# A change to a kernel

A Trainium2 kernel in Tile. Each change is traced through the code before it is run; then its result is given, and at the end why.

## The inputs

From the reference program:

~~~python
D_MODEL = 1024
BATCH = 1
SEQ = 512
DEPTH = 1
D_MIX = 2 * D_MODEL
D_POOL = D_MIX // 2
D_MLSTM = D_MIX - D_POOL
POOL_WINDOWS = (2, 4, 8, 16)
N_POOL_GROUPS = len(POOL_WINDOWS)
POOL_GROUP_DIM = D_POOL // N_POOL_GROUPS
N_HEADS = 4
HEAD_DIM = D_MLSTM // N_HEADS
QKV_BLOCK = 4
N_QKV_BLOCKS = D_MLSTM // QKV_BLOCK
CONV_WIDTH = 5
CHUNK = 128
N_DIRS = 2
EPS = 1e-6
NEG_INF = -1e30
DEPTH_2 = 2
N_MIXERS = 2
HEAD_DIM_2 = 64
ROPE_THETA = 10000.0
NORM_EPS = 1e-6
NSA_HEADS = 16
NSA_KV_HEADS = 4
CMP_LEN = 32
CMP_STRIDE = 16
CMP_HIDDEN = 256
SLC_LEN = 64
SLC_TOPK = 16
WIN_LEN = 512
FORCE_BONUS = 1e4
SLC_Q_CHUNK = 16
NSA_IN_DIM = NSA_HEADS * HEAD_DIM_2 + 6 * NSA_KV_HEADS * HEAD_DIM_2 + 3 * NSA_HEADS
SWA_HEADS = 16
SWA_KV_HEADS = 2
SWA_WINDOW = 128
SWA_IN_DIM = SWA_HEADS * HEAD_DIM_2 + 2 * SWA_KV_HEADS * HEAD_DIM_2
Q_BLOCK = 128
D_FF = 2816
CONV_WIDTH_2 = 3
N_A = (DEPTH_2 + 1) // 2
N_B = DEPTH_2 // 2
_drawn_inputs = setup_inputs
def setup_inputs(seed=0):
    out = dict(first_inputs(seed))
    for name, value in second_inputs(seed + 1).items():
        if name != "x":
            out[name + "_2"] = value
    return out
def setup_inputs(seed=0):
    import zlib
    import numpy as np
    out = dict(_drawn_inputs(seed))
    spreads = {}
    factors = {'conv_b': 3.187,
     'nsa_cmp_pe_2': 6.799,
     'nsa_gate_b_2': 3.787,
     'swa_b_qkv_2': 2.982,
     'swa_sinks_2': 59.28,
     'swa_b_o_2': 23.921,
     'ffn_conv_b_2': 3.977,
     'norm_mix_2': 6.056,
     'norm_ffn_2': 2.712,
     'norm_final_2': 7.768}
    for name, (base, spread) in spreads.items():
        noise = np.random.default_rng([zlib.crc32(name.encode()), seed]).standard_normal(out[name].shape)
        drawn = base * np.exp(spread * noise) if base else spread * noise
        out[name] = __import__('jax').numpy.asarray(drawn.astype(out[name].dtype))
    for name, factor in factors.items():
        out[name] = (out[name] * factor).astype(out[name].dtype)
    return out
~~~

## The kernel

This version passes the check below. Parts that the changes do not touch are left out, as marked.

~~~python
from contextlib import ExitStack
import numpy as np
import concourse.bacc as bacc
import concourse.bass as bass
import concourse.tile as tile
from concourse import mybir
from concourse.bass_utils import run_bass_kernel_spmd
from concourse.masks import make_identity
F32 = mybir.dt.float32
F32R = mybir.dt.float32r
BF16 = mybir.dt.bfloat16
I32 = mybir.dt.int32
AF = mybir.ActivationFunctionType
OP = mybir.AluOpType
AX = mybir.AxisListType.X
PSUM = bass.MemoryType.PSUM
D = 1024
T = 512
NT = 4
KC = 8
DFF = 2816
NF = DFF // 128
SEGS = ((0, 8), (8, 8), (16, 6))
EPS = 1e-6
NEG = -1e30
POOL_WINDOWS = (2, 4, 8, 16)
class Model:
    def __init__(self, ctx, tc, a, out, stop=None):
        self.ctx, self.tc, self.nc, self.a, self.out = ctx, tc, tc.nc, a, out
        nc = tc.nc
        self.uid = 0
        self.rot_ps = 0
        self.wpool = False
        con = self.con = ctx.enter_context(tc.tile_pool(name="con", bufs=1))
        self.per = ctx.enter_context(tc.tile_pool(name="per", bufs=1))
        self.wp = ctx.enter_context(tc.tile_pool(name="wp", bufs=1))
        self.ps = ctx.enter_context(tc.tile_pool(name="ps", bufs=1, space=PSUM))
        self.H = self.per.tile([128, KC, T], F32, name="H")
        self.first_loads()
        self.ident = con.tile([128, 128], F32, name="ident")
        make_identity(nc, self.ident)
        self.identb = con.tile([128, 128], BF16, name="identb")
        make_identity(nc, self.identb)
        self.ones = con.tile([128, 1], F32, name="ones")
        nc.gpsimd.memset(self.ones, 1.0)
    def first_loads(self):
        nc, a = self.nc, self.a
        vec = self.con.tile([128, a["vecs"].shape[1]], F32, name="vec")
        nc.scalar.dma_start(vec, a["vecs"])
        nc.sync.dma_start(self.H[:, 0:1, :], a["xT"][:, 0:1, :])
        self.first = self.unit(a["w_in"], 0)
        for k0, k1 in ((1, 2), (2, 4), (4, 6), (6, 8)):
            nc.sync.dma_start(self.H[:, k0:k1, :], a["xT"][:, k0:k1, :])
        self.vec, self.voff = vec, VOFF
    def v(self, name, i=0, n=1):
        o = self.voff[name][0] + i
        return self.vec[:, o:o + n]
    def n(self, s):
        self.uid += 1
        return f"{s}{self.uid}"
    def psum(self, tag, bufs, shape=(128, 512)):
        return self.ps.tile(list(shape), F32, name=self.n(tag), tag=tag, bufs=bufs)
    def mm_ps(self, shape=(128, 512)):
        return self.psum("mm", 2, shape)
    def tp_ps(self, shape=(128, 512)):
        return self.psum("tp", 2, shape)
    def s_ps(self, shape=(128, 512)):
        return self.psum("S", 3, shape)
    def o_ps(self, shape=(128, 512)):
        return self.psum("po", 1, shape)
    def wide_ps(self, shape=(128, 512)):
        self.rot_ps = (self.rot_ps + 1) % 6
        return (self.mm_ps, self.s_ps, self.s_ps, self.mm_ps, self.s_ps, self.o_ps)[self.rot_ps](shape)
    def raw(self, dram, i, cols=1024):
        r = self.wp.tile([128, 1024], F32, name=self.n("wr"), tag="wr", bufs=3)
        self.nc.sync.dma_start(r[:, :cols], dram[i])
        return r
    def unit(self, dram, i, cols=1024):
        nc = self.nc
        r = self.raw(dram, i, cols)
        h = self.wp.tile([128, 1024], F32R, name=self.n("wh"), tag="wh", bufs=3)
        l = self.wp.tile([128, 1024], F32R, name=self.n("wl"), tag="wl", bufs=3)
        nc.scalar.copy(h[:, :cols], r[:, :cols])
        (nc.gpsimd if self.wpool else nc.vector).tensor_tensor(l[:, :cols], r[:, :cols], h[:, :cols], op=OP.subtract)
        return h, l
    def mm3(self, ps, wh, wl, xh, xl, first, last):
        mm = self.nc.tensor.matmul
        mm(ps, wh, xh, start=first, stop=False)
        mm(ps, wh, xl, start=False, stop=False)
        mm(ps, wl, xh, start=False, stop=last)
    def linear(self, dram, i, xh, xl, nk=KC, m=128, wide=False, pre=None, n=T):
        wh, wl = pre or self.unit(dram, i, nk * m)
        ps = self.wide_ps() if wide else self.mm_ps()
        for k in range(nk):
            c = slice(k * m, (k + 1) * m)
            self.mm3(ps[:m, :n], wh[:, c], wl[:, c], xh[k], xl[k], k == 0, k == nk - 1)
        return ps
    def split(self, src, pool, tag, bufs, shape=(128, 512), scale=None):
        nc = self.nc
        h = pool.tile(list(shape), F32R, name=self.n(tag + "h"), tag=tag + "h", bufs=bufs)
        l = pool.tile(list(shape), F32R, name=self.n(tag + "l"), tag=tag + "l", bufs=bufs)
        self.split_into(h, l, src, scale)
        return h, l
    def split_into(self, h, l, src, scale=None):
        nc = self.nc
        if scale is None:
            nc.scalar.copy(h, src)
            nc.vector.tensor_tensor(l, src, h, op=OP.subtract)
        else:
            nc.scalar.activation(h, src, AF.Copy, scale=scale)
            nc.vector.scalar_tensor_tensor(l, src, scale, h, op0=OP.mult, op1=OP.subtract)
    def newton(self, var, n):
        nc, V = self.nc, self.nc.vector
        t = lambda s, d=F32: self.con.tile([128, n], d, name=self.n(s), tag=s, bufs=2)
        yi, y, hv, q = t("nwi", I32), t("nwy"), t("nwh"), t("nwq")
        V.tensor_single_scalar(yi, var.bitcast(I32), 1, op=OP.logical_shift_right)
        V.tensor_scalar(y.bitcast(I32), yi, -1, 0x5F3759DF, op0=OP.mult, op1=OP.add)
        V.tensor_scalar(hv, var, -0.5, None, op0=OP.mult)
        for it in range(3):
            V.tensor_tensor(q, y, y, op=OP.mult)
            V.tensor_tensor(q, q, hv, op=OP.mult)
            V.scalar_tensor_tensor(y, q, 1.5, y, op0=OP.add, op1=OP.mult)
        return y
    def colsum(self, acc):
        ps = self.tp_ps([128, NT])
        for j in range(NT):
            self.nc.tensor.matmul(ps[:, j:j + 1], acc[:, j * 128:(j + 1) * 128], self.ones,
                                  start=True, stop=True)
        return ps
    def bcast(self, col, out):
        ps = self.tp_ps()
        for j in range(NT):
            self.nc.tensor.matmul(ps[:, j * 128:(j + 1) * 128],
                                  col[:, j:j + 1].to_broadcast([128, 128]), self.ident,
                                  start=True, stop=True)
        self.nc.scalar.copy(out, ps)
    def rstd(self, acc):
        ps = self.colsum(acc)
        var = self.con.tile([128, NT], F32, name=self.n("var"), tag="var", bufs=2)
        self.nc.vector.tensor_scalar(var, ps, 1.0 / D, EPS, op0=OP.mult, op1=OP.add)
        return self.newton(var, NT)
    def xin(self, k, gain):
        nc = self.nc
        h = self.per.tile([128, T], F32R, name=self.n("xh"), tag="xh", bufs=KC)
        l = self.per.tile([128, T], F32R, name=self.n("xl"), tag="xl", bufs=KC)
        self.split_into(h, l, self.H[:, k, :], gain)
        return h, l
    def accsq(self, k, acc, scale=None):
        nc = self.nc
        dst = self.per.tile([128, T], F32, name=self.n("sq"), tag="sq", bufs=3)
        acc = dst if k == 0 else acc
        if scale is None:
            nc.scalar.activation(dst, self.H[:, k, :], AF.Square)
        else:
            nc.scalar.activation(dst, self.H[:, k, :], AF.Square, scale=scale)
        if k:
            e = nc.vector if k == KC - 1 else nc.gpsimd
            e.tensor_tensor(acc, acc, dst, op=OP.add)
        return acc
    def norm_x(self, gname):
        xs = [self.xin(k, self.v(gname, k)) for k in range(KC)]
        return [x[0] for x in xs], [x[1] for x in xs]
    def norm_r(self):
        acc = None
        for k in range(KC):
            acc = self.accsq(k, acc)
        y = self.rstd(acc)
        rb = self.per.tile([128, T], F32, name=self.n("rb"), tag="rb", bufs=1)
        self.bcast(y, rb)
        return rb
    def first_block(self):
        tc, nc, a = self.tc, self.nc, self.a
        V, G, S, PE = nc.vector, nc.gpsimd, nc.scalar, nc.tensor
        with ExitStack() as ctx:
            lp = ctx.enter_context(tc.tile_pool(name="l0", bufs=1))
            mxp = lp.tile([128, KC, T + 4], F32, name="mxp")
            cc = lp.tile([128, KC, T], F32, name="cc")
# ... lines 178 to 180 left out
            gp_ = l0g.enter_context(tc.tile_pool(name="l0g", bufs=1))
# ... lines 182 to 185 left out
            weff = gp_.tile([128, 16, 100], F32, name="weff")
            G.memset(weff, 0.0)
            for m in range(KC):
                ps = pre[m] if m < 2 else self.linear(a["w_in"], m, xh, xl, wide=True)
                V.tensor_tensor(mxp[:, m, 2:T + 2], ps, rb, op=OP.mult)
                acc = gp_.tile([128, T], F32, name=self.n("cv"), tag="cv", bufs=2)
# ... lines 192 to 206 left out
            with tc.tile_pool(name="l0a", bufs=1) as pp:
                self.pool_mixer(pp, xh, xl, rb)
            with tc.tile_pool(name="l0b", bufs=1) as hp:
                self.mlstm(hp, mxp, cc, xh, xl, rb)
    def fold_gates(self, gp_, weff):
        nc, a = self.nc, self.a
        V = nc.vector
        wg = gp_.tile([128, 24, 4, 16], F32, name="wg")
        co = gp_.tile([128, 24, 4], F32, name="co")
# ... lines 216 to 225 left out
    def gates(self, lp, pp, gps):
        nc = self.nc
        V, G, S, PE = nc.vector, nc.gpsimd, nc.scalar, nc.tensor
        t = lambda s: pp.tile([36, T], F32, name=s)
# ... lines 230 to 233 left out
        S.activation(ex, ex, AF.Exp, scale=-1.0)
        S.activation(ex, ex, AF.Ln, bias=1.0)
# ... lines 236 to 246 left out
        nmh = lp.tile([36, T], F32R, name="nmh")
        nml = lp.tile([36, T], F32R, name="nml")
        S.activation(nmh, M, AF.Copy, scale=-1.0)
        V.scalar_tensor_tensor(nml, M, -1.0, nmh, op0=OP.mult, op1=OP.subtract)
        identr = lp.tile([36, 36], F32R, name="identr")
# ... lines 252 to 257 left out
        gcol = lp.tile([128, NT, 36], F32, name="gcol")
        ecol = lp.tile([128, NT, 36], F32, name="ecol")
# ... lines 260 to 262 left out
    def pool_mixer(self, pp, xh, xl, rb):
        nc, a = self.nc, self.a
        V, G, S, PE = nc.vector, nc.gpsimd, nc.scalar, nc.tensor
        W = T + 16
        pinv = pp.tile([128, 4, 16], F32, name="pinv")
# ... lines 268 to 271 left out
        for g, w in enumerate(POOL_WINDOWS):
# ... lines 273 to 275 left out
            for i in range(2):
                ps = self.linear(a["w_in"], 8 + 4 * g + i, xh, xl, wide=True)
                up = pp.tile([128, W], F32, name=self.n("up"), tag="up", bufs=2)
# ... lines 279 to 282 left out
                for st in range(g + 1):
                    n = pp.tile([128, W], F32, name=self.n("sw"), tag="sw", bufs=3)
# ... lines 285 to 299 left out
            for i in range(2):
                m = 2 * g + i
                ps = self.linear(a["w_in"], 8 + 4 * g + 2 + i, xh, xl, wide=True)
                z = pp.tile([128, T], F32, name=self.n("pz"), tag="pz", bufs=3)
# ... lines 304 to 316 left out
    def mlstm(self, hp, mxp, cc, xh, xl, rb):
        nc, a = self.nc, self.a
        V, G, S, PE = nc.vector, nc.gpsimd, nc.scalar, nc.tensor
        gcol, ecol, nmh, nml, identr = self.gate_tiles
        ST = {}
        def qk(hd):
# ... lines 323 to 340 left out
            vh = hp.tile([128, NT, 258], F32R, name=self.n("vh"), tag="vh", bufs=2)
            vl = hp.tile([128, NT, 258], F32R, name=self.n("vl"), tag="vl", bufs=2)
# ... lines 343 to 353 left out
            mb = hp.tile([128, 2, T], F32, name=self.n("mb"), tag="mb", bufs=1)
# ... lines 355 to 362 left out
        def scores(hd):
            qh, ql, kh, kl, vh, vl, mb = ST[hd]
            P = {}
            for i in range(NT):
# ... lines 367 to 370 left out
                for d in range(2):
                    t0, t1 = (128 * i, T) if d == 0 else (0, 128 * (i + 1))
                    w = t1 - t0
                    e = hp.tile([128, T], F32, name=self.n("e"), tag="e", bufs=4)
# ... lines 375 to 381 left out
                    ph = hp.tile([128, w], F32R, name=self.n("ph"), tag=f"ph{d}{i}", bufs=1)
                    pl = hp.tile([128, w], F32R, name=self.n("pl"), tag=f"pl{d}{i}", bufs=1)
# ... lines 384 to 386 left out
        def values(hd, P):
            qh, ql, kh, kl, vh, vl, mb = ST[hd]
            mv = hp.tile([128, NT, 2], F32, name=self.n("mv"), tag="mv", bufs=2)
            hs = hp.tile([128, NT, 256], F32, name=self.n("hs"), tag="hs", bufs=1)
            for j in range(NT):
                num = []
                rd = hp.tile([128, 2], F32, name=self.n("rd"), tag="rd", bufs=2)
# ... lines 394 to 408 left out
                st = hp.tile([128, 6], F32, name=self.n("st"), tag="st", bufs=2)
# ... lines 410 to 412 left out
        def tail(hd, hs, mv):
            var = hp.tile([128, NT], F32, name=self.n("lv"), tag="lv", bufs=2)
# ... lines 415 to 426 left out
        def mz(m):
            ps = self.linear(a["w_in"], 24 + m, xh, xl)
            V.tensor_tensor(mxp[:, m, 2:T + 2], ps, rb, op=OP.mult)
        def silu(ms):
            for m in ms:
                z = mxp[:, m, 2:T + 2]
                self.tc.keep_in_program_order(S.activation(z, z, AF.Silu))
        qk(0)
        for hd in range(4):
            P = scores(hd)
# ... lines 437 to 455 left out
    def mm3h(self, ps, lh, ll, rh, rl, first, last):
        mm = self.nc.tensor.matmul
        mm(ps, lh, rh, start=first, stop=False)
        mm(ps, lh, rl, start=False, stop=False)
        mm(ps, ll, rh, start=False, stop=last)
    def mid_norm_x(self):
        V = self.nc.vector
        gg = self.con.tile([128, KC], F32, name="gg")
        V.tensor_tensor(gg, self.v("norm_out_g", 0, KC), self.v("norm_mix0", 0, KC), op=OP.mult)
        xh, xl = [], []
        for k in range(KC):
            h, l = self.xin(k, gg[:, k:k + 1])
            xh.append(h)
            xl.append(l)
        return xh, xl
    def mid_norm_r(self):
        V = self.nc.vector
        a1 = a2 = None
        for k in range(KC):
            a1 = self.accsq(k, a1)
            a2 = self.accsq(k, a2, self.v("norm_out_g", k))
        y1 = self.rstd(a1)
        ps = self.colsum(a2)
        v2 = self.con.tile([128, NT], F32, name="v2")
        V.tensor_tensor(v2, y1, y1, op=OP.mult)
        V.tensor_tensor(v2, v2, ps, op=OP.mult)
        V.tensor_scalar(v2, v2, 1.0 / D, EPS, op0=OP.mult, op1=OP.add)
        y2 = self.newton(v2, NT)
        V.tensor_tensor(y2, y2, y1, op=OP.mult)
        rb = self.per.tile([128, T], F32, name=self.n("rb"), tag="rb", bufs=1)
        self.bcast(y2, rb)
        return rb, y1
    def rot_half(self, pool, src):
        r = self.per.tile([128, T], F32, name=self.n("rot"), tag="sq", bufs=3)
        for b in range(4):
            self.nc.sync.dma_start(r[32 * b:32 * b + 32], src[32 * (b ^ 1):32 * (b ^ 1) + 32])
        return r
    def rope(self, pool, ps, cs, out, bias=None):
        V, G, S = self.nc.vector, self.nc.gpsimd, self.nc.scalar
        x = self.per.tile([128, T], F32, name=self.n("sq"), tag="sq", bufs=3)
        if bias is None:
            S.copy(x, ps)
        else:
            S.activation(x, ps, AF.Identity, bias=bias)
            ps = x
        r = self.rot_half(pool, x)
        G.tensor_tensor(r, r, cs[1], op=OP.mult)
        V.tensor_tensor(out, ps, cs[0], op=OP.mult)
        V.tensor_tensor(out, out, r, op=OP.add)
    def dup_k(self, kh, kl, kf, gp):
        V, S = self.nc.vector, self.nc.scalar
        s = slice(64 * gp, 64 * gp + 64)
        o = slice(64 - 64 * gp, 128 - 64 * gp)
        S.activation(kh[s], kf[s], AF.Copy, scale=0.125)
        V.scalar_tensor_tensor(kl[s], kf[s], 0.125, kh[s], op0=OP.mult, op1=OP.subtract)
        S.copy(kh[o], kh[s])
        S.copy(kl[o], kl[s])
    def stack_q(self, pool, qf, par, bufs):
        V, S = self.nc.vector, self.nc.scalar
        qs = pool.tile([128, T], F32R, name=self.n("qs"), tag="qs", bufs=bufs)
        s = slice(64 * par, 64 * par + 64)
        o = slice(64 - 64 * par, 128 - 64 * par)
        S.copy(qs[s], qf[s])
        V.tensor_tensor(qs[o], qf[s], qs[s], op=OP.subtract)
        return qs
    def stack_pair(self, pool, qf, bufs, lbufs):
        nc = self.nc
        a, b = [pool.tile([128, T], F32R, name=self.n("qs"), tag="qs", bufs=bufs) for _ in range(2)]
        lo = pool.tile([128, T], F32R, name=self.n("ql"), tag="ql", bufs=lbufs)
        self.split_into(a, lo, qf)
        for o, i in ((b[64:128], a[64:128]), (b[0:64], lo[64:128]), (a[64:128], lo[0:64])):
            nc.sync.dma_start(o.bitcast(F32), i.bitcast(F32))
        return [a, b]
    def v_nat(self, pool, vT, tag, bufs):
        nc = self.nc
        ps = self.tp_ps([128, NT, 2, 64])
        for j in range(NT):
            nc.tensor.transpose(ps[:, j], vT[:, j * 128:(j + 1) * 128], self.ident)
        v = pool.tile([128, NT, 2, 128], F32R, name=self.n(tag), tag=tag, bufs=bufs)
        self.split_into(v[:, :, :, 0:64], v[:, :, :, 64:128], ps)
        return v
    def attn_consts(self, pool):
        nc = self.nc
        G = nc.gpsimd
        self.caus = pool.tile([128, 128], BF16, name="caus")
        G.memset(self.caus, 0.0)
        G.affine_select(self.caus, self.caus, pattern=[[-1, 128]], base=0, channel_multiplier=1,
                        compare_op=OP.is_ge, fill=NEG)
    def pt_bank(self, pool, srcs):
        ps = self.tp_ps([128, 2, 2, 128])
        for x in range(2):
            for h in range(2):
                self.nc.tensor.transpose(ps[:, x, h, :], srcs[x][h], self.ident)
        return self.split(ps, pool, "pt", 3, shape=(128, 2, 2, 128))
    def pv(self, o, v, ph, pl, first, last):
        self.nc.tensor.matmul(o, v, ph, start=first, stop=False)
        self.nc.tensor.matmul(o, v, pl, start=False, stop=last)
    def o_evac(self, pool, po, oh, ol, jp, cp=None):
        nc = self.nc
        V, S = nc.vector, nc.scalar
        c = slice(256 * jp, 256 * jp + 256)
        t = pool.tile([128, 2, 128], F32, name=self.n("ot"), tag="ot", bufs=2)
        lo, hi = slice(0, 64), slice(64, 128)
        S.copy(t[lo], po[hi, :, 0, :])
        S.copy(t[hi], po[lo, :, 1, :])
        V.tensor_tensor(t[lo], po[lo, :, 0, :], t[lo], op=OP.add)
        V.tensor_tensor(t[hi], po[hi, :, 1, :], t[hi], op=OP.add)
        t = t.rearrange("p j q -> p (j q)")
        if cp is not None:
            V.tensor_tensor(t, cp[:, c], t, op=OP.add)
        self.split_into(oh[:, c], ol[:, c], t)
    def nsa(self):
        tc, nc, a = self.tc, self.nc, self.a
        V, G, S, PE = nc.vector, nc.gpsimd, nc.scalar, nc.tensor
        with tc.tile_pool(name="nsa", bufs=1) as ap:
            self.attn_consts(ap)
            cos = ap.tile([128, T], F32, name="cos")
            sin = ap.tile([128, T], F32, name="sin")
            bd = ap.tile([128, 4, 64], F32, name="bd")
            vbd = ap.tile([64, 4, 128], F32, name="vbd")
            gn = ap.tile([128, NT, 48], F32, name="gn")
            cmb = ap.tile([128, NT, 32], F32, name="cmb")
            rm = ap.tile([128, NT, 2], F32, name="rm")
            G.memset(bd, 0.0)
            G.memset(vbd, 0.0)
            G.memset(cmb, 0.0)
            G.affine_select(cmb, cmb, pattern=[[128, NT], [-16, 32]], base=-31, channel_multiplier=1,
# ... lines 583 to 589 left out
            X = {}
            pre = [self.linear(a["nsa_w"], i, xh, xl, wide=True) for i in range(2)]
# ... lines 592 to 595 left out
            pe = ap.tile([128, 2, 32], F32, name="pe")
            nc.scalar.dma_start(pe, a["cmp_pe"])
            w2 = ap.tile([128, 2, 2, 128], F32, name="w2", tag="pth", bufs=3)
            nc.scalar.dma_start(w2, a["cmp_w2"])
            K, VV, Q, O = {}, {}, {}, {}
            def kproj(hf, wide=False):
                for b in range(2):
                    ps = self.linear(a["nsa_w"], 4 + 8 * hf + b, xh, xl, wide=wide)
                    kf = ap.tile([128, T], F32, name=self.n("kf"), tag="kf", bufs=2)
                    self.rope(ap, ps, cs, kf)
                    for gp in range(2):
                        if b == 0:
                            K[2 * hf + gp] = [ap.tile([128, 2, T], F32R, name=self.n("kd"), tag=x, bufs=2)
                                              for x in ("kdh", "kdl")]
                        kh, kl = K[2 * hf + gp]
                        self.dup_k(kh[:, b], kl[:, b], kf, gp)
            def vproj(hf, wide=False):
                for b in range(2):
                    ps = self.linear(a["nsa_w"], 6 + 8 * hf + b, xh, xl, wide=wide)
                    vT = ap.tile([128, T], F32, name=self.n("vT"), tag="kf", bufs=2)
                    V.tensor_tensor(vT, ps, rb, op=OP.mult)
                    VV[b, hf] = self.v_nat(ap, vT, f"vn{b}", 1)
            def qproj(p, wide=False):
                g = p // 2
                ps = self.linear(a["nsa_w"], 8 + 8 * (p // 4) + p % 4, xh, xl, wide=wide)
                qf = ap.tile([128, T], F32, name=self.n("qf"), tag="kf", bufs=2)
                self.rope(ap, ps, cs, qf)
                q = [self.stack_q(ap, qf, par, 6) for par in range(2)]
                Q[p] = [q, qf]
            def cprobs(p):
                Q[p][1] = self.cmp_probs(ap, p, Q[p][1], bd, gn, cmb, rm)
            def cvals(p):
                Q[p][1] = self.cmp_vals(ap, p, Q[p][1], vbd)
            def att(fill):
                steps = [(p, j) for p in range(8) for j in range(NT)]
                P = {}
# ... lines 632 to 635 left out
                for n, (p, j) in enumerate(steps):
# ... lines 637 to 640 left out
                    if j == 0:
                        if p < 5:
                            oh = ap.tile([128, T], F32R, name=self.n("oh"), tag="oh", bufs=5)
                            ol = ap.tile([128, T], F32R, name=self.n("ol"), tag="ol", bufs=5)
                        else:
                            oh = self.per.tile([128, T], F32R, name=self.n("oh"), tag="xh", bufs=KC)
                            ol = self.per.tile([128, T], F32R, name=self.n("ol"), tag="xl", bufs=KC)
                        O[p] = (oh, ol)
                    if j % 2 == 0:
                        po = self.o_ps([128, 2, 2, 128])
                    self.nsa_vals(ap, p, j, P.pop(n), VV, po)
                    if j % 2 == 1:
                        self.o_evac(ap, po, oh, ol, j // 2, Q[p][1])
            def wo(hf, ms, wide=False):
                oh, ol = zip(*[O[4 * hf + i] for i in range(4)])
                for m in ms:
                    ps = self.linear_half(a["nsa_wo"], hf, m, oh, ol, wide)
                    V.tensor_tensor(self.H[:, m, :], ps, self.H[:, m, :], op=OP.add)
            def cproj(kv, pre=None):
                blk = [ap.tile([128, 8, 124], F32, name=self.n("blk"), tag="p", bufs=4) for _ in range(2)]
                for m in range(2):
                    ps = pre[m] if pre else self.linear(a["nsa_w"], 2 * kv + m, xh, xl, wide=True)
                    f = ap.tile([128, T], F32, name=self.n("cf"), tag="kf", bufs=2)
                    if kv == 0:
                        self.rope(ap, ps, cs, f)
                    else:
                        V.tensor_tensor(f, ps, rb, op=OP.mult)
                    self.cmp_blocks(blk, f, m, pe[:, kv])
                return blk
            def gate_proj():
                ps = self.linear(a["nsa_g"], 0, xh, xl, m=48, wide=True)
                gt = ap.tile([48, T], F32, name="gt", tag="kf", bufs=2)
                V.tensor_tensor(gt, ps[:48], rb[:48], op=OP.mult)
                V.tensor_scalar(gt, gt, self.v("nsa_gate_b")[:48], None, op0=OP.add)
                gp = self.tp_ps([128, NT, 48])
                for j in range(NT):
                    PE.transpose(gp[:, j, :], gt[:, j * 128:(j + 1) * 128], self.ident[:48, :48])
                S.activation(gn, gp, AF.Exp, scale=-1.0)
                V.tensor_scalar(gn, gn, 1.0, None, op0=OP.add)
                V.reciprocal(gn, gn)
            def settle():
                r1 = ap.tile([128, T], F32, name="r1", tag="kf", bufs=2)
                self.bcast(y1, r1)
                for k in range(KC):
                    V.scalar_tensor_tensor(self.H[:, k, :], self.H[:, k, :], self.v("norm_out_g", k), r1,
                                           op0=OP.mult, op1=OP.mult)
            bk = cproj(0, pre)
            bv = cproj(1)
            kproj(0, True)
            self.compress(ap, 0, bk, w2, bd, vbd)
            self.compress(ap, 1, bv, w2, bd, vbd)
            settle()
            gate_proj()
            vproj(0, True)
            qproj(0, True)
            cprobs(0)
            qproj(1)
            cvals(0)
            L = lambda f, *x: (lambda: f(*x))
# ... lines 700 to 702 left out
            add(0, 2, qproj, 2)
            add(0, 2, cvals, 1)
            add(1, 0, qproj, 3)
            add(1, 1, cprobs, 2)
            add(2, 0, qproj, 4)
            add(2, 1, cvals, 2)
            add(2, 1, cprobs, 3)
            add(2, 3, cvals, 3)
            add(3, 0, kproj, 1)
            add(3, 1, cprobs, 4)
            add(3, 3, qproj, 5)
            add(3, 3, cvals, 4)
            add(3, 3, cprobs, 5)
            add(4, 0, vproj, 1)
            add(4, 0, qproj, 6)
            add(4, 2, cvals, 5)
            add(4, 2, cprobs, 6)
            add(5, 1, qproj, 7)
            add(5, 1, cprobs, 7)
            add(5, 2, wo, 0, range(0, 2))
# ... lines 723 to 728 left out
            wo(1, range(8), True)
    def linear_half(self, dram, hf, m, xh, xl, wide=False):
        if m % 2 == 0:
            self.wo = self.unit(dram, 4 * hf + m // 2)
        ps = self.wide_ps() if wide else self.mm_ps()
        for k in range(4):
            c = slice((m % 2) * 512 + k * 128, (m % 2) * 512 + k * 128 + 128)
            self.mm3(ps, self.wo[0][:, c], self.wo[1][:, c], xh[k], xl[k], k == 0, k == 3)
        return ps
    def cmp_probs(self, ap, p, qf, bd, gn, cmb, rm):
        nc = self.nc
        V, G, S, PE = nc.vector, nc.gpsimd, nc.scalar, nc.tensor
        g = p // 2
        sh = [128, NT, 2, 32]
        pc = ap.tile(sh, F32, name=self.n("pc"), tag="pc", bufs=2)
        cs = self.tp_ps(sh)
        for j in range(NT):
            PE.matmul(cs[:, j], qf[:, j * 128:(j + 1) * 128], bd[:, g, :], start=True, stop=True)
        V.tensor_tensor(pc, cs, cmb[:, :, None, :].to_broadcast(sh), op=OP.add)
        mx = ap.tile([128, NT, 2], F32, name=self.n("cmx"), tag="cmx", bufs=2)
        V.tensor_reduce(mx, pc, axis=AX, op=OP.max)
        G.tensor_tensor(pc, pc, mx[:, :, :, None].to_broadcast(sh), op=OP.subtract)
        S.activation(pc, pc, AF.Exp)
        V.tensor_reduce(mx, pc, axis=AX, op=OP.add)
        V.reciprocal(mx, mx)
        gv = gn.rearrange("p j (h b) -> p j h b", b=3)
        V.tensor_tensor(mx, mx, gv[:, :, 2 * p:2 * p + 2, 0], op=OP.mult)
        V.tensor_tensor(mx, mx, rm, op=OP.mult)
        G.tensor_tensor(pc, pc, mx[:, :, :, None].to_broadcast(sh), op=OP.mult)
        return pc
    def cmp_vals(self, ap, p, pc, vbd):
        nc = self.nc
        S, PE = nc.scalar, nc.tensor
# ... lines 762 to 765 left out
        pct = self.per.tile([64, T], F32, name=self.n("pct"), tag="sq", bufs=3)
# ... lines 767 to 769 left out
        cpt = ap.tile([128, T], F32, name=self.n("cpt"), tag="cpt", bufs=2)
        S.copy(cpt, cp)
        return cpt
    def nsa_soft(self, ap, p, j, q, kv, gn):
        nc = self.nc
        V, G, S, PE = nc.vector, nc.gpsimd, nc.scalar, nc.tensor
# ... lines 776 to 778 left out
        nm = ap.tile([128, 2, 2, 2], F32, name=self.n("nm"), tag="nm", bufs=3)
        P = []
        for h in range(2):
            qj = q[h][:, j * 128:(j + 1) * 128]
            t2 = ap.tile([128, 2, T if j > 1 else 256], F32, name=self.n("p"), tag="p" if j > 1 else "p0", bufs=4)
# ... lines 784 to 807 left out
        for h in range(2):
            for b in range(2):
                t = P[2 * h + b]
                if b and h:
                    S.mul(t[:, :w], t[:, :w], nm[:, 1, h, b:b + 1])
                elif b:
# ... lines 814 to 817 left out
    def nsa_vals(self, ap, p, j, P, VV, po):
        g, hf = p // 2, p // 4
        blocks = [(b, i) for i in range(j + 1) for b in range(2)]
        for x in range(0, len(blocks), 2):
            two = blocks[x:x + 2]
            ph, pl = self.pt_bank(ap, [[P[2 * h + b][:, i * 128:(i + 1) * 128] for h in range(2)]
                                       for b, i in two])
            for y, (b, i) in enumerate(two):
                self.pv(po[:, j % 2], VV[b, hf][:, i, g % 2, :], ph[:, y], pl[:, y],
                        x + y == 0, x + y == len(blocks) - 1)
    def cmp_blocks(self, blk, f, m, pe):
        nc = self.nc
        for gp in range(2):
# ... lines 831 to 833 left out
            for lp in range(2):
                for hi in range(2):
                    e = nc.gpsimd if lp and hi else nc.vector
                    o = blk[hi][64 * lp:64 * lp + 64, :, g * 31:(g + 1) * 31]
                    pb = pe[s, 16 * hi + lp:16 * hi + 16:2]
                    e.tensor_tensor(o, fv[:, lp::2, hi:31 + hi], pb[:, :, None].to_broadcast([64, 8, 31]),
                                    op=OP.add)
    def compress(self, pool, kv, blk, w2, bd, vbd):
        nc, a = self.nc, self.a
        V, S, PE = nc.vector, nc.scalar, nc.tensor
        hps = [self.wide_ps([128, 124]) for _ in range(2)]
        for q in range(4):
            w = self.raw(a["cmp_w1"], 4 * kv + q)
            for jj in range(4):
                j = 4 * q + jj
                for m in range(2):
                    PE.matmul(hps[m], w[:, jj * 256 + m * 128:jj * 256 + m * 128 + 128], blk[j // 8][:, j % 8, :],
                              start=(j == 0), stop=(j == 15))
        x = pool.tile([128, 2, 124], F32, name=self.n("gx"), tag="pc", bufs=2)
        t = pool.tile([128, 2, 124], F32, name=self.n("gt_"), tag="pc", bufs=2)
        for m in range(2):
            S.copy(x[:, m], hps[m])
        V.tensor_tensor(t, x, x, op=OP.mult)
        V.tensor_scalar(t, t, 0.044715, 1.0, op0=OP.mult, op1=OP.add)
        V.tensor_tensor(t, t, x, op=OP.mult)
        S.activation(t, t, AF.Tanh, scale=0.7978845608028654)
        V.scalar_tensor_tensor(x, t, 1.0, x, op0=OP.add, op1=OP.mult)
        V.tensor_scalar(x, x, 0.5, None, op0=OP.mult)
        if kv == 0:
            ps = self.tp_ps([128, 4, 31])
            for m in range(2):
                PE.matmul(ps, w2[:, 0, m, :], x[:, m, :], start=(m == 0), stop=(m == 1))
            V.tensor_scalar(bd[0:64, :, 0:31], ps[0:64], 0.125, None, op0=OP.mult)
            V.tensor_scalar(bd[64:128, :, 32:63], ps[64:128], 0.125, None, op0=OP.mult)
        else:
            ps = self.tp_ps([31, 4, 64])
            for g in range(4):
                for m in range(2):
                    PE.matmul(ps[:, g, :], x[:, m, g * 31:(g + 1) * 31], w2[:, 1, m, 0:64],
                              start=(m == 0), stop=(m == 1))
            for h in range(2):
                V.tensor_copy(vbd[32 * h:32 * h + 31, :, h * 64:h * 64 + 64], ps)
    def swa_tables(self):
        tc, nc, a = self.tc, self.nc, self.a
        V, G = nc.vector, nc.gpsimd
        ap = self.swa_early = self.ctx.enter_context(tc.tile_pool(name="swae", bufs=1))
        prev = ap.tile([128, 128], BF16, name="prev")
        G.memset(prev, 0.0)
        G.affine_select(prev, prev, pattern=[[1, 128]], base=-1, channel_multiplier=-1,
                        compare_op=OP.is_ge, fill=NEG)
        self.attn_consts(ap)
        cos = ap.tile([128, T], F32, name="cos")
        sin = ap.tile([128, T], F32, name="sin")
        nc.scalar.dma_start(cos, a["rope"][0])
        nc.scalar.dma_start(sin, a["rope"][1])
        sk = ap.tile([128, 32], F32, name="sk")
        nc.scalar.dma_start(sk[:, 0:16], bass.AP(tensor=a["sinks"].tensor, offset=a["sinks"].offset,
                                              ap=[[0, 128], [1, 16]]))
        self.swa_tabs = (prev, cos, sin, sk)
    def swa(self):
        tc, nc, a = self.tc, self.nc, self.a
        V, G, S, PE = nc.vector, nc.gpsimd, nc.scalar, nc.tensor
        ep = self.swa_early
        prev, cos, sin, sk = self.swa_tabs
        with tc.tile_pool(name="swa", bufs=1) as ap:
            cs = (cos, sin)
            xh, xl = self.norm_x("norm_mix1")
            pre = [self.linear(a["swa_w"], i, xh, xl, wide=True) for i in range(2)]
            rb = self.norm_r()
            Q, O = {}, {}
            def proj(i, wide=False):
                ps = pre[i] if i < 2 else self.linear(a["swa_w"], i, xh, xl, wide=wide)
                t = ep.tile([128, T], F32, name=self.n("pj"), tag="pj", bufs=2)
                V.tensor_tensor(t, ps, rb, op=OP.mult)
                return t
            def qproj(p, wide=False):
                t = proj(2 + p, wide)
                qf = ap.tile([128, T], F32, name=self.n("qf"), tag="qf", bufs=2)
                self.rope(ep, t, cs, qf, bias=self.v("swa_b", p))
                if p:
                    Q[p] = self.stack_pair(ap, qf, 8, 2)
                else:
                    Q[p] = [self.stack_q(ap, qf, par, 8) for par in range(2)]
            def soft(p, j):
                kh, kl = K[p // 4]
# ... lines 919 to 931 left out
                nm = ap.tile([128, 2, 2], F32, name=self.n("nm"), tag="nm", bufs=4)
                V.tensor_reduce(nm[:, 0], sp[:, :, :w], axis=AX, op=OP.max, negate=True)
                t = ap.tile([128, 2, 256], F32, name=self.n("p"), tag="p", bufs=6)
# ... lines 935 to 942 left out
            def vals(p, j, t, po):
# ... lines 944 to 949 left out
                th = ap.tile([128, 2, 2, 128], F32R, name=self.n("pth"), tag="pth", bufs=3)
                tl = ap.tile([128, 2, 2, 128], F32R, name=self.n("ptl"), tag="ptl", bufs=3)
# ... lines 952 to 956 left out
            def att(fill, ahead):
                steps = [(p, j) for p in range(8) for j in range(NT)]
                P = [soft(*x) for x in steps[:ahead]]
                for n, (p, j) in enumerate(steps):
# ... lines 961 to 964 left out
                    if j == 0:
                        if p < 5:
                            oh = ap.tile([128, T], F32R, name=self.n("oh"), tag="oh", bufs=5)
                            ol = ap.tile([128, T], F32R, name=self.n("ol"), tag="ol", bufs=5)
                        else:
                            oh = self.per.tile([128, T], F32R, name=self.n("oh"), tag="xh", bufs=KC)
                            ol = self.per.tile([128, T], F32R, name=self.n("ol"), tag="xl", bufs=KC)
# ... lines 972 to 977 left out
            def wo(g, ms, wide=False):
                oh, ol = zip(*[O[4 * g + i] for i in range(4)])
                for m in ms:
                    ps = self.linear_half(a["swa_wo"], g, m, oh, ol, wide)
                    if g == 0:
                        V.scalar_tensor_tensor(self.H[:, m, :], ps, self.v("swa_b_o", m), self.H[:, m, :],
                                               op0=OP.add, op1=OP.add)
                    else:
                        V.tensor_tensor(self.H[:, m, :], ps, self.H[:, m, :], op=OP.add)
            t = proj(0, True)
            kf = ep.tile([128, T], F32, name="kf")
            self.rope(ep, t, cs, kf, bias=self.v("swa_b", 8))
            K = []
            for gp in range(2):
                K.append([ep.tile([128, T], F32R, name=self.n("kd"), tag=x + str(gp)) for x in ("kdh", "kdl")])
# ... lines 993 to 996 left out
            VV = self.v_nat(ep, t, "vn", 1)
            VZ = ap.tile([128, NT, 2, 128], F32R, name="vz")
# ... lines 999 to 1003 left out
            L = lambda f, *x: (lambda: f(*x))
# ... lines 1005 to 1018 left out
    def ffn(self, l):
        tc, nc, a = self.tc, self.nc, self.a
        V, G, S, PE = nc.vector, nc.gpsimd, nc.scalar, nc.tensor
        if l:
            self.fin = self.ctx.enter_context(tc.tile_pool(name="fin", bufs=1))
        with tc.tile_pool(name=f"ffn{l}", bufs=1) as fp:
# ... lines 1025 to 1028 left out
            def up(seg):
                f0, nf = SEGS[seg]
                gh, gl = [], []
                for f in range(f0, f0 + nf):
                    ps = pre[0] if f == 0 else self.linear(a[f"ffn_gu{l}"], 2 * f, xh, xl, wide=True)
                    t = fp.tile([128, T + 2], F32, name=self.n("fa"), tag="fa", bufs=2)
                    G.memset(t[:, 0:2], 0.0)
                    V.tensor_tensor(t[:, 2:T + 2], ps, rb, op=OP.mult)
                    c = fp.tile([128, T], F32, name=self.n("fc"), tag="fc", bufs=3)
# ... lines 1038 to 1048 left out
            def down(seg, g):
                f0, nf = SEGS[seg]
                for m in range(KC):
                    ps = self.linear(a[f"ffn_d{l}{seg}"], m, g[0], g[1], nk=nf, wide=True)
                    V.tensor_tensor(self.H[:, m, :], ps, self.H[:, m, :], op=OP.add)
            def down_last(g):
                nf = SEGS[2][1]
                for hf in range(2):
                    c = slice(256 * hf, 256 * hf + 256)
                    gh, gl = [[x[:, c] for x in g[i]] for i in range(2)]
                    for m in range(KC):
                        ps = self.linear(a[f"ffn_d{l}2"], m, gh, gl, nk=nf, wide=True, n=256)
                        V.tensor_tensor(self.H[:, m, c], ps[:, :256], self.H[:, m, c], op=OP.add)
                        if hf and m == 3:
                            self.final_half(0)
# ... lines 1064 to 1072 left out
    def final_half(self, hf):
        nc, fp = self.nc, self.fin
        V, G, S, PE = nc.vector, nc.gpsimd, nc.scalar, nc.tensor
# ... lines 1076 to 1078 left out
        for k in range(KC):
            d = fp.tile([128, W], F32, name=self.n("fs"), tag="fs", bufs=3)
# ... lines 1081 to 1085 left out
        ps = self.tp_ps([128, nb])
        for j in range(nb):
            PE.matmul(ps[:, j:j + 1], acc[:, j * 128:(j + 1) * 128], self.ones, start=True, stop=True)
        var = self.con.tile([128, nb], F32, name=self.n("fv"), tag="fv", bufs=2)
# ... lines 1090 to 1095 left out
        rb = fp.tile([128, W], F32, name=self.n("frb"), tag="frb", bufs=2)
# ... lines 1097 to 1107 left out
    def final(self):
        self.final_half(1)
    def dump(self):
        for k in range(KC):
            self.nc.sync.dma_start(self.out[k * 128:(k + 1) * 128, :], self.H[:, k, :])
VECS = [("norm_in_g", 8), ("conv_w", 40), ("conv_b", 8), ("skip_w", 8), ("mh_norm_w", 8), ("pool_scale", 8),
# ... lines 1114 to 1116 left out
VOFF = {}
# ... lines 1118 to 1121 left out
def _build(tc, a, out, stop=None):
    with ExitStack() as ctx:
        m = Model(ctx, tc, a, out)
        stages = [m.first_block, m.nsa, lambda: (m.swa_tables(), m.ffn(0)), m.swa, lambda: m.ffn(1), m.final]
        n = len(stages) if stop is None else stop
        for s in stages[:n]:
            s()
        if n < len(stages):
            m.dump()
def _cols(x):
    x = np.asarray(x).reshape(-1, 128)
    return np.ascontiguousarray(x.T)
def _tiles(w, m=128):
    k, n = w.shape
    return np.ascontiguousarray(
        w.reshape(k // 128, 128, n // m, m).transpose(2, 1, 0, 3).reshape(n // m, 128, (k // 128) * m))
def _halves(w):
    x = w.reshape(2, 4, 128, 4, 2, 128).transpose(0, 3, 2, 4, 1, 5)
    return np.ascontiguousarray(x.reshape(8, 128, 1024))
def _blockdiag(w):
    out = np.zeros((128, 8, 128), w.dtype)
    b = w.reshape(8, 32, 4, 4)
    for n in range(32):
        out[4 * n:4 * n + 4, :, 4 * n:4 * n + 4] = b[:, n].transpose(1, 0, 2)
    return out.reshape(128, 1024)
def layout(i):
    i = {k: np.asarray(x) for k, x in i.items()}
    A = {}
# ... lines 1150 to 1160 left out
    bd = np.stack([_blockdiag(x) for x in (hd[0].transpose(0, 2, 1), hd[1].transpose(0, 2, 1), hd[2])]).reshape(3, 128, 4, 256)
# ... lines 1162 to 1184 left out
    for hf in range(2):
# ... lines 1186 to 1198 left out
    w2 = i["nsa_cmp_w2_2"][0].reshape(2, 2, 128, 64).transpose(2, 0, 1, 3)
# ... lines 1200 to 1226 left out
def _body(tc, *aps, names, stop=None):
    _build(tc, dict(zip(names, aps[:-1])), aps[-1], stop)
def kernel(**inputs):
    A = layout(inputs)
    names = list(A)
    nc = bacc.Bacc("TRN2", target_bir_lowering=False, num_devices=1, dynamic_dma_scratch_size=4096)
    aps = [nc.dram_tensor(n, A[n].shape, mybir.dt.from_np(A[n].dtype), kind="ExternalInput").ap() for n in names]
    out = nc.dram_tensor("out", (D, T), F32, kind="ExternalOutput").ap()
    with tile.TileContext(nc) as tc:
        _body(tc, *aps, out, names=names)
    if not nc.is_finalized():
        nc.finalize()
    r = run_bass_kernel_spmd(nc, [A], core_ids=[0])
    return np.ascontiguousarray(r.results[0]["out"].T)[None]
~~~

## The check

Each version is built for the chip and then run in the instruction-level simulator with its race detector on. The run must end, and the outputs must be finite and agree with the reference within bounds. A version can fail by a data race, a semaphore race, a deadlock, NaN or inf, wrong values, a read of memory that it has not written, or a refusal by the build. The simulator fills memory that was never written with NaN and refuses most reads of bytes that still belong to an earlier tile. Tile gives a tile its slot at its first write; tiles of one tag take their slots in the order in which the code first writes them, while other ready work may be reordered; a deadlock over slots is found when the kernel is built. The race detector takes semaphore waits and drains, with what follows from them, as order. Queue order serves between TensorE's matmuls and transposes, except in the row-tile case below; on another engine it does not order a compute instruction's write after an earlier compute instruction's read, whatever the distance. It also counts as data races, when nothing orders them, two engines on one PSUM bank and 32-partition quadrant, reads included; two matmuls from different row tiles of one tiling mode into one bank and quadrant; and two Pool instructions in which different Q7 cores both read or both write the same 16 partitions, the cores being counted from each operand's start partition. A wait on an engine's compute instruction covers its earlier compute instructions. Most reads of SBUF or PSUM bytes last written under another tensor's name are refused, padding included.

## Change 1, to the kernel above

~~~diff
--- before.py
+++ after.py
@@ -31,6 +31,7 @@
         self.uid = 0
         self.rot_ps = 0
         self.wpool = False
+        self.banks = 6
         con = self.con = ctx.enter_context(tc.tile_pool(name="con", bufs=1))
         self.per = ctx.enter_context(tc.tile_pool(name="per", bufs=1))
         self.wp = ctx.enter_context(tc.tile_pool(name="wp", bufs=1))
@@ -69,10 +70,10 @@
     def o_ps(self, shape=(128, 512)):
         return self.psum("po", 1, shape)
     def wide_ps(self, shape=(128, 512)):
-        self.rot_ps = (self.rot_ps + 1) % 6
+        self.rot_ps = (self.rot_ps + 1) % self.banks
         return (self.mm_ps, self.s_ps, self.s_ps, self.mm_ps, self.s_ps, self.o_ps)[self.rot_ps](shape)
     def raw(self, dram, i, cols=1024):
-        r = self.wp.tile([128, 1024], F32, name=self.n("wr"), tag="wr", bufs=3)
+        r = self.wp.tile([128, 1024], F32, name=self.n("wr"), tag="wr", bufs=4)
         self.nc.sync.dma_start(r[:, :cols], dram[i])
         return r
     def unit(self, dram, i, cols=1024):
@@ -587,8 +588,8 @@
             nc.scalar.dma_start(cos, a["rope"][0])
             nc.scalar.dma_start(sin, a["rope"][1])
             xh, xl = self.mid_norm_x()
-            X = {}
-            pre = [self.linear(a["nsa_w"], i, xh, xl, wide=True) for i in range(2)]
+            self.banks = 5
+            pre = [self.linear(a["nsa_w"], i, xh, xl, wide=True) for i in range(3)]
             rb, y1 = self.mid_norm_r()
             for t in (cos, sin):
                 V.tensor_tensor(t, t, rb, op=OP.mult)
@@ -598,8 +599,8 @@
             w2 = ap.tile([128, 2, 2, 128], F32, name="w2", tag="pth", bufs=3)
             nc.scalar.dma_start(w2, a["cmp_w2"])
             K, VV, Q, O = {}, {}, {}, {}
-            def kproj(hf, wide=False):
-                for b in range(2):
+            def kproj(hf, b=None, wide=False):
+                for b in range(2) if b is None else (b,):
                     ps = self.linear(a["nsa_w"], 4 + 8 * hf + b, xh, xl, wide=wide)
                     kf = ap.tile([128, T], F32, name=self.n("kf"), tag="kf", bufs=2)
                     self.rope(ap, ps, cs, kf)
@@ -609,8 +610,8 @@
                                               for x in ("kdh", "kdl")]
                         kh, kl = K[2 * hf + gp]
                         self.dup_k(kh[:, b], kl[:, b], kf, gp)
-            def vproj(hf, wide=False):
-                for b in range(2):
+            def vproj(hf, b=None, wide=False):
+                for b in range(2) if b is None else (b,):
                     ps = self.linear(a["nsa_w"], 6 + 8 * hf + b, xh, xl, wide=wide)
                     vT = ap.tile([128, T], F32, name=self.n("vT"), tag="kf", bufs=2)
                     V.tensor_tensor(vT, ps, rb, op=OP.mult)
@@ -620,7 +621,10 @@
                 ps = self.linear(a["nsa_w"], 8 + 8 * (p // 4) + p % 4, xh, xl, wide=wide)
                 qf = ap.tile([128, T], F32, name=self.n("qf"), tag="kf", bufs=2)
                 self.rope(ap, ps, cs, qf)
-                q = [self.stack_q(ap, qf, par, 6) for par in range(2)]
+                if p > 1:
+                    q = self.stack_pair(ap, qf, 6, 1)
+                else:
+                    q = [self.stack_q(ap, qf, par, 6) for par in range(2)]
                 Q[p] = [q, qf]
             def cprobs(p):
                 Q[p][1] = self.cmp_probs(ap, p, Q[p][1], bd, gn, cmb, rm)
@@ -656,10 +660,11 @@
                 for m in ms:
                     ps = self.linear_half(a["nsa_wo"], hf, m, oh, ol, wide)
                     V.tensor_tensor(self.H[:, m, :], ps, self.H[:, m, :], op=OP.add)
-            def cproj(kv, pre=None):
+            def cproj(kv):
                 blk = [ap.tile([128, 8, 124], F32, name=self.n("blk"), tag="p", bufs=4) for _ in range(2)]
                 for m in range(2):
-                    ps = pre[m] if pre else self.linear(a["nsa_w"], 2 * kv + m, xh, xl, wide=True)
+                    i = 2 * kv + m
+                    ps = pre[i] if i < 3 else self.linear(a["nsa_w"], i, xh, xl, wide=True)
                     f = ap.tile([128, T], F32, name=self.n("cf"), tag="kf", bufs=2)
                     if kv == 0:
                         self.rope(ap, ps, cs, f)
@@ -684,23 +689,36 @@
                 for k in range(KC):
                     V.scalar_tensor_tensor(self.H[:, k, :], self.H[:, k, :], self.v("norm_out_g", k), r1,
                                            op0=OP.mult, op1=OP.mult)
-            bk = cproj(0, pre)
+            bk = cproj(0)
             bv = cproj(1)
-            kproj(0, True)
-            self.compress(ap, 0, bk, w2, bd, vbd)
-            self.compress(ap, 1, bv, w2, bd, vbd)
+            kproj(0, 0, True)
+            ck = self.compress(ap, 0, bk, w2, bd, vbd)
+            cv = self.compress(ap, 1, bv, w2, bd, vbd)
+            kproj(0, 1, True)
+            next(ck)
+            gate_proj()
+            next(ck)
+            vproj(0, 0, True)
+            next(ck)
+            vproj(0, 1, True)
+            next(ck)
             settle()
-            gate_proj()
-            vproj(0, True)
             qproj(0, True)
+            next(cv)
+            next(ck)
+            qproj(1, True)
+            next(cv)
             cprobs(0)
-            qproj(1)
+            qproj(2, True)
+            next(cv)
+            next(cv)
+            next(cv)
+            self.banks = 6
             cvals(0)
             L = lambda f, *x: (lambda: f(*x))
             fill = {}
             add = lambda p, j, f, *x: fill.setdefault(4 * p + j, []).append(L(f, *x))
             add(0, 1, cprobs, 1)
-            add(0, 2, qproj, 2)
             add(0, 2, cvals, 1)
             add(1, 0, qproj, 3)
             add(1, 1, cprobs, 2)
@@ -841,24 +859,26 @@
     def compress(self, pool, kv, blk, w2, bd, vbd):
         nc, a = self.nc, self.a
         V, S, PE = nc.vector, nc.scalar, nc.tensor
-        hps = [self.wide_ps([128, 124]) for _ in range(2)]
+        hps = self.o_ps([128, 2, 124])
         for q in range(4):
             w = self.raw(a["cmp_w1"], 4 * kv + q)
             for jj in range(4):
                 j = 4 * q + jj
                 for m in range(2):
-                    PE.matmul(hps[m], w[:, jj * 256 + m * 128:jj * 256 + m * 128 + 128], blk[j // 8][:, j % 8, :],
-                              start=(j == 0), stop=(j == 15))
-        x = pool.tile([128, 2, 124], F32, name=self.n("gx"), tag="pc", bufs=2)
-        t = pool.tile([128, 2, 124], F32, name=self.n("gt_"), tag="pc", bufs=2)
-        for m in range(2):
-            S.copy(x[:, m], hps[m])
+                    PE.matmul(hps[:, m], w[:, jj * 256 + m * 128:jj * 256 + m * 128 + 128], blk[j // 8][:, j % 8, :],
+                              start=(j == 0 and m == 0), stop=(j == 15 and m == 1))
+            if q < 3:
+                yield
+        x = pool.tile([128, 2, 124], F32, name=self.n("gx"), tag="gx", bufs=2)
+        t = pool.tile([128, 2, 124], F32, name=self.n("gt_"), tag="gx", bufs=2)
+        S.copy(x, hps)
         V.tensor_tensor(t, x, x, op=OP.mult)
         V.tensor_scalar(t, t, 0.044715, 1.0, op0=OP.mult, op1=OP.add)
         V.tensor_tensor(t, t, x, op=OP.mult)
         S.activation(t, t, AF.Tanh, scale=0.7978845608028654)
         V.scalar_tensor_tensor(x, t, 1.0, x, op0=OP.add, op1=OP.mult)
         V.tensor_scalar(x, x, 0.5, None, op0=OP.mult)
+        yield
         if kv == 0:
             ps = self.tp_ps([128, 4, 31])
             for m in range(2):
@@ -873,6 +893,7 @@
                               start=(m == 0), stop=(m == 1))
             for h in range(2):
                 V.tensor_copy(vbd[32 * h:32 * h + 31, :, h * 64:h * 64 + 64], ps)
+        yield
     def swa_tables(self):
         tc, nc, a = self.tc, self.nc, self.a
         V, G = nc.vector, nc.gpsimd
~~~

### Trace

1. The diff, hunk by hunk.
- `self.banks = 6` and `% self.banks`: the `wide_ps` rotation can omit index 5, `o_ps` (tag "po", one bank).
- `raw`: tag "wr" goes from 3 to 4 slots of 4096 B per partition.
- `nsa`: `banks = 5`; `pre` holds 3 PSUM tiles across `mid_norm_r`; `X` goes.
- `kproj`, `vproj`: an optional single `b`.
- `qproj`: `stack_pair(ap, qf, 6, 1)` for p > 1; tag "qs" (6), new tag "ql" (1), three SBUF-to-SBUF DMAs.
- `cproj`: takes `pre[i]` for i < 3.
- Prologue: interleaved with generators `ck`, `cv`; `qproj(2)` moves ahead of `cvals(0)`; `banks = 6` again.
- `compress`: one "po" tile `[128, 2, 124]` for both groups, new `start`/`stop`, new tag "gx" (2), five yields.

2. Do the generators run to their end? Yields: after q = 0, 1, 2; after the GELU; after the final writes. Five `next` calls run everything. `next(ck)` stands after `kproj(0, 1)`, `gate_proj`, `vproj(0, 0)`, `vproj(0, 1)`, and once after the first `next(cv)`: five. `next(cv)`: one, one, then three: five. No StopIteration is raised.

3. Are `bd` and `vbd` written before their reads? The fifth `next(ck)` writes `bd` before `cprobs(0)`; the fifth `next(cv)` writes `vbd` before `cvals(0)`. `gate_proj` writes `gn` before `cmp_probs` reads it. All three are in order.

4. Two groups in one bank. `hps` is 248 fp32 = 992 B, one bank; group m = 0 owns columns 0–123, m = 1 columns 124–247, on all 128 partitions. At j = 0, m = 0, `start` is true. The Trainium skill, "PSUM — Partial Sum Buffer", states that this clears the bits of the whole bank on the written quadrants, and that a later group on disjoint columns finds its bits clear and overwrites. So j = 0, m = 1 overwrites, and j = 1..15 add in both. Another `start` in that bank would spoil this, but `hps` holds the single "po" slot until `S.copy(x, hps)`; with `banks = 5` the indices are 0–4 and no `wide_ps` reaches "po". `stop` on the last matmul only has no effect on data by the same page. The sums are right.

5. Does the single "po" slot deadlock? ck's `hps` is last read by `S.copy(x, hps)` in the fourth `next(ck)`; cv's first write comes later in the code, after `qproj(0, True)`. cv's `hps` is read in its fourth step, before `att` calls `o_ps`. Each holder is released without needing its successor.

6. Three `pre` tiles. Three consecutive indices of (mm, S, S, mm, S) modulo 5 give at most two "mm" (3, 4, 0) and at most two "S". If `rot_ps` is 5 on entry, (5 + 1) % 5 = 1, still in range. "mm" has 2 slots, "S" has 3. `mid_norm_r` uses `tp_ps` through `colsum` and `bcast`, so `rb` never needs a held bank. The tiles fit.

7. Tag "p" (4 slots): `bk` and `bv` fill it; `gate_proj`, `vproj`, `qproj`, `cmp_probs` do not use it. They are released in the fourth steps of ck and cv, before `att`. Tag "pth" holds only `w2` in this stretch.

8. Tag "gx" (2 slots). First writes: x(ck), t(ck) in ck step 4, then x(cv), t(cv) in cv step 4. x(ck) is last read in ck step 5, which the code places earlier. This closes without a cycle.

9. Tag "qs" (6 slots): `qproj` 0, 1, 2 take two each, six in all, exactly full. `qproj(3)` at step (1, 0) waits on pair 0, as it did when `qproj(2)` stood at (0, 2). The count is unchanged.

10. Tag "kf" (2 slots). `qf` is kept in `Q[p]` until `cprobs(p)` reads it. First writes in order: cf ×4, kf, kf, gt, vT, vT, r1, qf0, qf1, qf2. qf2 needs qf0's slot; `cprobs(0)` precedes `qproj(2)` and frees it. qf1 is freed at `add(0, 1, cprobs, 1)`. The next "kf" tile is qf3 at (1, 0), and it takes qf1's slot; qf2 stays until (1, 1). qf4 at (2, 0) takes qf2's slot. `kproj, 1` at (3, 0) rotates two tiles through qf3's slot while qf4 is held until (3, 1), as before the change; `b=None` keeps both halves. No tile waits on a later reader.

11. Tags "pc" and "cpt": pc0 is written at `cprobs(0)`, read at `cvals(0)`; pc1 follows at (0, 1). `compress` no longer uses "pc", which only eases it.

12. Does `stack_pair` give what `stack_q` gave? `stack_q` par 0: hi of head 0 on 0:64, lo on 64:128. par 1: hi of head 1 on 64:128, lo on 0:64. `stack_pair`: `a` = hi of all, `lo` = remainder; then `b[64:128]` ← `a[64:128]`, `b[0:64]` ← `lo[64:128]`, `a[64:128]` ← `lo[0:64]`. The layouts match. The third DMA overwrites what the first reads and what the subtraction reads. The Trainium skill, "DMA: Bandwidth & Descriptors", warns that a shared queue does not order two DMAs; the order comes from Tile's write-after-read dependency on tile `a`. Both sides are `bitcast(F32)`, so no cast is asked of the sync queue. Both halves of `b` are written before use. The single "ql" slot is released by its two DMA reads.

13. Tag "wr" (4): each `raw` in `compress` is consumed by the eight matmuls written directly after it, within the same step. No slot is held across a yield beyond those reads.

14. `settle` now follows `vproj(0, 1)`. It rewrites `H`; projections read `xh`, `xl`, made earlier. Its place does not alter values.

15. Space. Growth per partition: "wr" +4096 B for the whole kernel; in `nsa` "ql" +2048 B and "gx" 2 × 992 = 1984 B, about 8 KiB there. Printed items in `nsa`, KiB: `per` H 16, xh 16, xl 16, sq 6, rb 2 = 56; `wp` 40; `con` about 2; cos/sin 4, bd 1, vbd 2, gn/cmb 1.3, pth 6, ptl 6, kf 4, kd 16, vn 8, qs 12, oh/ol 20, p 16, p0 8, pc 2, cpt 4, ot 2, ql 2, gx 2 = about 116.5. Sum about 215. The Trainium skill, "SBUF — State Buffer", gives 224 KiB per partition; `dynamic_dma_scratch_size=4096` leaves about 220. In bytes: 57344 + 40960 + 119200 = 217504, plus `con` (ident 512, identb 256, `vec`, small tags), against 225280, leaving about 7.7 KB for `con`. The width of `vec` and the allocations of `first_block`, `ffn` and `swa` are partly left out, so those totals cannot be formed.

16. Weighing. Flags, slot orders, generator counts and layouts all close. No fault is certain. The open risk is SBUF space, where the margin is a few KiB and other phases cannot be summed; that would be a refusal by the build. The riskiest new access is the m = 1 group in the shared "po" bank, closed by `start=(j == 0 and m == 0)`. The version is expected to pass.

Verdict before the run: it passes the check (chance of passing: 72 in 100).

### Result

The version passed the check.

## Why change 1 passed

A near version deadlocked:

~~~text
DeadlockException: Deadlock detected!
Tile gt_785_4196 (needed by I-4198, InstTensorTensor from kernel.py::875) is waiting for a slot of tag 'pc' of pool 'nsa' (bufs=2); all of that tag's slots are held by gx784_4195, pc769_4109.
Tile p846_4460 (needed by I-4467, InstActivation from kernel.py::821) is waiting for a slot of tag 'p0' of pool 'nsa' (bufs=4); all of that tag's slots are held by p792_4227, p794_4236, p797_4252, p799_4261.
Tile S877_4605 (needed by I-4606, InstMatmult from kernel.py::804) is waiting for a slot of tag 'S' of pool 'ps' (bufs=3); all of that tag's slots are held by S847_4461, S849_4470, S875_4596.
[cut]
~~~

From that version to this one:

~~~diff
--- before.py
+++ after.py
@@ -870,6 +870,6 @@
             if q < 3:
                 yield
-        x = pool.tile([128, 2, 124], F32, name=self.n("gx"), tag="pc", bufs=2)
-        t = pool.tile([128, 2, 124], F32, name=self.n("gt_"), tag="pc", bufs=2)
+        x = pool.tile([128, 2, 124], F32, name=self.n("gx"), tag="gx", bufs=2)
+        t = pool.tile([128, 2, 124], F32, name=self.n("gt_"), tag="gx", bufs=2)
         S.copy(x, hps)
         V.tensor_tensor(t, x, x, op=OP.mult)
~~~

The weakest place was the two GELU scratch tiles of `compress`. The fourth `next(cv)` writes `x` and `t`, and the change puts it between `cprobs(0)`, which writes a "pc" tile, and `cvals(0)`, which reads that tile last. `tag="gx", bufs=2` gives `x` and `t` two slots of their own.

The near version kept `tag="pc", bufs=2`, so three tiles were live on two slots. Its message shows `gt_785_4196` waiting while `gx784_4195` and `pc769_4109` hold both.
- `x` cannot be released, because `V.tensor_tensor(t, x, x, op=OP.mult)` needs a slot for `t`.
- `pc769` waits for `cmp_vals`, whose reads are left out. They likely queue behind the fifth step's `self.tp_ps([31, 4, 64])`, which needs the finished `x`.
- The "p0" and "S" waits are likely downstream.

The deciding rule comes from the code and the message, not from a skill page: tiles of one tag that must be live together cannot outnumber `bufs`. The original kernel shared "pc" safely because both `compress` calls ended before `cprobs(0)`. The K generator still ends there, and in "gx" its `x` is last read before the V generator's `x` is written.

The shared "po" bank rests on `start=(j == 0 and m == 0)`, by the rule that step 4 states, and `self.banks = 5` keeps `wide_ps` off that single slot meanwhile; on the chip, not run.

The trace in hindsight. The forecast was right. Step 8, the order of the "gx" slots, decided it, with steps 4 and 5 on the "po" bank.

Step 11 falls short in "which only eases it": with two "pc" slots and the steps in this order the move off "pc" is required, since three tiles on two slots deadlocked in the near version. Step 16 therefore never weighed it. Step 7 is loose: only `blk[1]` is held until the fourth step, since `blk[0]` is last read at j = 7, in the second step; this does no harm. Step 15's "119200" is off: its listed items add to 118976 B, and it skips 704 B of small printed tiles (`caus`, `pe`, `rm`, "nm", "cmx").

Steps 9 to 11 rested on left-out lines of `att` and `cmp_vals`, and step 15 on left-out allocations. The pass settles the SBUF space doubt and those slot orders for this build.

To carry over. When a routine is split into generator steps and interleaved with other work, list for each tag it allocates which tiles of that tag are still live at each step's new position, and compare the count with `bufs`. A tag that was shared safely while the routines ran one after another can deadlock once they overlap.
